# A change to a kernel

A Trainium2 kernel in raw Bass. Each change is traced through the code before it is run; then its result is given, and at the end why.

## The inputs

From the reference program:

~~~python
D_MODEL = 1024
BATCH = 1
SEQ = 512
DEPTH = 4
N_MIXERS = 3
N_A_LAYERS = (DEPTH + 2) // 3
N_B_LAYERS = (DEPTH + 1) // 3
N_C_LAYERS = DEPTH // 3
NORM_EPS = 1e-6
NEG_BIG = -1e30
LB_FLOOR = 1e-30
A_WIDTH = D_MODEL
A_HEAD_DIM = 128
A_HEADS = A_WIDTH // A_HEAD_DIM
A_CHUNK = 64
B_HEAD_DIM = 64
B_HEADS = D_MODEL // B_HEAD_DIM
B_WIDTH = B_HEADS * B_HEAD_DIM
DILATED_GROUPS = ((128, 1), (512, 4), (2048, 16))
B_N_GROUPS = len(DILATED_GROUPS)
ALIBI_MAX_EXP = 8.0
C_WIDTH = D_MODEL
C_CHUNK = 128
C_GROUPS = 8
C_GROUP_DIM = C_WIDTH // C_GROUPS
kernel_name = 'hybrid_hgrn2_dilated_gmlp'
_drawn_inputs = setup_inputs
def setup_inputs(seed: int = 0) -> dict:
    key = jax.random.key(seed)
    ks = jax.random.split(key, 16)
    nrm = jax.random.normal
    f32 = jnp.float32
    return {
        'x': nrm(ks[0], (BATCH, SEQ, D_MODEL), f32),
        'norm_w': 1.0 + 0.02 * nrm(ks[1], (DEPTH, D_MODEL), f32),
        'a_w_in': nrm(ks[2], (N_A_LAYERS, D_MODEL, 4 * A_WIDTH), f32) * D_MODEL ** -0.5,
        'a_lower_bounds': 0.1 * nrm(ks[3], (N_A_LAYERS, A_WIDTH), f32),
        'a_o_norm_w': 1.0 + 0.02 * nrm(ks[4], (N_A_LAYERS, A_HEAD_DIM), f32),
        'a_w_out': nrm(ks[5], (N_A_LAYERS, A_WIDTH, D_MODEL), f32) * A_WIDTH ** -0.5,
        'b_w_in': nrm(ks[6], (N_B_LAYERS, D_MODEL, (3 * B_N_GROUPS + 1) * B_WIDTH), f32) * D_MODEL ** -0.5,
        'b_q_norm_w': 1.0 + 0.02 * nrm(ks[7], (N_B_LAYERS, B_N_GROUPS, B_HEAD_DIM), f32),
        'b_k_norm_w': 1.0 + 0.02 * nrm(ks[8], (N_B_LAYERS, B_N_GROUPS, B_HEAD_DIM), f32),
        'b_w_out': nrm(ks[9], (N_B_LAYERS, B_WIDTH, D_MODEL), f32) * B_WIDTH ** -0.5,
        'c_w_in': nrm(ks[10], (N_C_LAYERS, D_MODEL, 3 * C_WIDTH), f32) * D_MODEL ** -0.5,
        'c_v_norm_w': 1.0 + 0.02 * nrm(ks[11], (N_C_LAYERS, C_WIDTH), f32),
        'c_v_norm_b': 0.02 * nrm(ks[12], (N_C_LAYERS, C_WIDTH), f32),
        'c_w_s': nrm(ks[13], (N_C_LAYERS, C_GROUPS, C_CHUNK, C_CHUNK), f32) * C_CHUNK ** -0.5,
        'c_b_s': 1.0 + 0.1 * nrm(ks[14], (N_C_LAYERS, C_GROUPS, C_CHUNK), f32),
        'c_w_out': nrm(ks[15], (N_C_LAYERS, C_WIDTH, D_MODEL), f32) * C_WIDTH ** -0.5,
    }
def setup_inputs(seed=0):
    import zlib
    import numpy as np
    out = dict(_drawn_inputs(seed))
    spreads = {}
    factors = {'a_lower_bounds': 8.0,
     'a_o_norm_w': 3.845,
     'b_q_norm_w': 8.0,
     'b_k_norm_w': 8.0,
     'c_v_norm_w': 8.0,
     'c_v_norm_b': 8.0}
    for name, (base, spread) in spreads.items():
        noise = np.random.default_rng([zlib.crc32(name.encode()), seed]).standard_normal(out[name].shape)
        drawn = base * np.exp(spread * noise) if base else spread * noise
        out[name] = __import__('jax').numpy.asarray(drawn.astype(out[name].dtype))
    for name, factor in factors.items():
        out[name] = (out[name] * factor).astype(out[name].dtype)
    return out
~~~

## The kernel

This version passes the check below. Parts that the changes do not touch are left out, as marked.

~~~python
from contextlib import ExitStack
import numpy as np
import concourse.bass as bass
from concourse import mybir
F32 = mybir.dt.float32
F32R = mybir.dt.float32r
U8 = mybir.dt.uint8
ALU = mybir.AluOpType
ACT = mybir.ActivationFunctionType
AX = mybir.AxisListType.X
P = 128
D = 1024
S = 512
KT = D // P
TT = S // P
HEADS = D // P
# ... lines 17 to 27 left out
WIDE = 4
NARROW = ((0, 0), (0, 1), (1, 0), (1, 1), (0, 2), (1, 2), (0, 3), (1, 3))
OUT_UNITS = WIDE + len(NARROW)
FINAL = tuple(WIDE + 1 + NARROW.index((1, t)) for t in range(4))
# ... lines 32 to 50 left out
LAYER_IN = (HEADS * A_CHUNKS, HEADS * B_CHUNKS, C_V_CHUNKS + C_UG_CHUNKS, HEADS * A_CHUNKS)
IN0 = [sum(LAYER_IN[:n]) + OUT_CHUNKS * n for n in range(4)]
OUT0 = [IN0[n] + LAYER_IN[n] for n in range(4)]
ACC_OF = (HEADS * A_CHUNKS, HEADS * B_BANKS, 4 * TT + C_UG_CHUNKS, HEADS * A_CHUNKS)
# ... lines 55 to 66 left out
    last = C_V_CHUNKS + C_UG_CHUNKS - 2
# ... lines 68 to 83 left out
    before = np.where(j >= i, j - i - P, MASKED)
# ... lines 85 to 93 left out
def build(nc, x, norm_w, a_w_in, a_lower_bounds, a_o_norm_w, a_w_out, b_w_in, b_q_norm_w, b_k_norm_w,
# ... lines 95 to 101 left out
    with ctx:
# ... lines 103 to 118 left out
        bound = sb("bound", [P, 5, 2, HEADS])
# ... lines 120 to 179 left out
        c_base, at = carve(at, HEADS, P)
        c_ones, at = carve(at, P)
        c_ws, at = carve(at, HEADS, P)
        c_wt, at = carve(at, HEADS, P)
        c_bs, at = carve(at, HEADS, P)
# ... lines 185 to 192 left out
        ps = [ctx.enter_context(nc.psum_tensor(f"ps{n}", [P, S], F32)) for n in (0, 1)]
        scores2 = ctx.enter_context(nc.psum_tensor("scores2", [P, 2 * S], F32))
        ps += [scores2[:, 0:S], scores2[:, S:2 * S]]
        ps += [ctx.enter_context(nc.psum_tensor(f"ps{n}", [P, S], F32)) for n in range(4, 8)]
        acc = ps[0:2]
        score = ps[2:4]
        turn = ps[4:6]
# ... lines 200 to 213 left out
        lo_done = sem("lo_done")
# ... lines 215 to 229 left out
        op_hi_set = sem("op_hi_set")
        op_lo_set = sem("op_lo_set")
        x_new = sem("x_new")
        out_ready = sem("out_ready")
# ... lines 234 to 288 left out
        w_copied = sem("w_copied")
# ... lines 290 to 295 left out
        mg_mul = sem("mg_mul")
# ... lines 297 to 332 left out
        def iterations(eng, body, peeled=0):
            body(0, 0, True, False, False)
            body(0, 1, True, True, False)
            with eng.Fori(1, HEADS // 2 - peeled) as j:
                body(j, 0, True, True, True)
                body(j, 1, True, True, True)
            for j in range(HEADS // 2 - peeled, HEADS // 2):
                body(j, 0, True, True, True)
                body(j, 1, True, True, True)
            body(HEADS // 2, 0, False, True, True)
            body(HEADS // 2, 1, False, False, True)
        def terms(a, b):
            return ((a[0], b[0]), (a[1], b[0]), (a[0], b[1]))
        def h_part(bufs, n, t, half):
            ks = slice(half * 4, half * 4 + 4)
            return bufs[1][:, t, ks] if n == 1 else bufs[0][:, ks, t * P:(t + 1) * P]
# ... lines 349 to 352 left out
            return buf[:].rearrange("p k (r a) -> p k r a", r=DIL[1])[:, :, :, 32 * t:32 * t + 32]
        def gathered(buf, t):
            return buf[:, t].rearrange("p k (r a) -> p k r a", r=DIL[1])
        def h_banks(n, t):
            if t == 1:
                return score
            if t == 2:
                return (obank, spare)
            return turn
        def keys_from(u):
            return P if u == 0 else 0
        def slot_half(bank, k):
            return bank[:, k * 2 * P:(k + 1) * 2 * P]
        def by_token(tokens):
            return tokens.rearrange("p (a r) -> p r a", r=DIL[1])
        def by_residue(bank):
            return bank[:].rearrange("p (r a) -> p r a", r=DIL[1])
        def tile_token(tokens):
            return tokens.rearrange("p (t a r) -> p t r a", t=TT, r=DIL[1])
        def tile_residue(tokens):
            return tokens.rearrange("p (r t a) -> p t r a", t=TT, r=DIL[1])
        def by_tile(bank):
# ... lines 375 to 380 stand in the diff
        def _(sp):
            def load(slot, src, n):
                if static(n):
                    if n >= RAW:
                        sp.wait_ge(lo_done, n - (RAW - 1))
                    sp.dma_start(raw[:, slot], src).then_inc(raw_landed[slot], 16)
                else:
                    split = sp.to_reg(n - (RAW - 1))
                    sp.dma_start(raw[:, slot], src).wait_op(lo_done, split, "sem-ge").then_inc(raw_landed[slot], 16)
            def load_columns(n0, w, cols):
                for c, col in enumerate(cols):
                    load((n0 + c) % RAW, columns(w, col), n0 + c)
            def load_layer(n, w, parts):
                per = len(parts)
                def body(j, par, proj, mix, end):
                    if proj:
                        for c, part in enumerate(parts):
                            if n == 0 and c < 2 and static(j) and j == 0 and par == 0:
                                continue
                            col = j * (2 * P) + (part * D + par * P)
                            if not static(col):
                                col = sp.snap(col)
# ... lines 403 to 409 left out
            for n in range(layers):
# ... lines 411 to 420 left out
                if n == 2:
# ... lines 422 to 424 left out
                    sp.dma_start(c_bs, c_b_s[0:1].to_broadcast([P, HEADS, P])).then_inc(s_cvec, 16)
                    load_columns(IN0[n], c_w_in[0], [D + c * P for c in range(C_V_CHUNKS)])
                    load_columns(IN0[n] + C_V_CHUNKS, c_w_in[0],
                                 [part * D + g * P for g in range(HEADS) for part in (0, 2)])
                load_columns(OUT0[n], w_out, [c * P for c in OUT_COLUMNS])
            for t in range(TT):
                for cols, units in ((slice(0, 768), FINAL[t] - 1), (slice(768, D), FINAL[t])) if t == TT - 1 else ((slice(0, D), FINAL[t]),):
                    sp.wait_ge(x_new, (layers - 1) * OUT_UNITS + units)
                    sp.dma_start(out[0, t * P:(t + 1) * P, cols], xt[:, t, cols]).then_inc(s_out, 16)
            sp.wait_ge(s_out, 16 * (TT + 1))
        @block.gpsimd
        def _(pool):
# ... lines 437 to 447 left out
            def layer_a(idx):
                H0 = HEADS * idx
# ... lines 450 to 474 left out
        def _(pe):
            def feature_step(bank, ring, k, tokens=slice(0, S)):
# ... lines 477 to 481 left out
            def token_step(bank, slots, k, t, tiled=False):
                if isinstance(slots, slice):
                    w = (w_hi[:, slots, k, :], w_lo[:, slots, k, :])
                else:
                    w = tuple(half[:, 0:2 * HALF].rearrange("p (h s) k c -> p h s k c", h=2)[:, :, 0:2, k, :]
                              for half in (w_hi, w_lo))
                if tiled:
                    h = (e_hi[:, t, k], e_lo[:, t, k])
                else:
                    h = (op_hi[:, k, t * P:(t + 1) * P], op_lo[:, k, t * P:(t + 1) * P])
                for p, (a, b) in enumerate(terms(h, w)):
                    last = nc.tensor.matmul(bank, a, b, start=(k == 0 and p == 0), stop=(k == KT - 1 and p == 2))
                return last
# ... lines 495 to 506 left out
                                                   xn[:, t % 2, kk * P:(kk + 1) * P], turned[:])
                    last.then_inc(xT_done, 1)
            def busy(count):
                for _ in range(count):
                    nc.tensor.matmul(acc[1][:, 0:P], zeros, zeros, start=True, stop=True)
            def spread_norm():
                for half in range(2):
                    nc.tensor.matmul((obank, spare)[half][:], ones_row, norm_row[:, half * S:(half + 1) * S],
                                     start=True, stop=True).then_inc(nrow_spread, 1)
            def opening():
                pe.wait_ge(zeros_set, 1)
                busy(4)
                pe.wait_ge(s_nrow, 16)
                spread_norm()
                transpose_x(0, 0)
                busy(2)
                transpose_x(0, 1)
                busy(9)
            def wide(n, k, tiles):
                pe.wait_ge(y_lo, KT * n + k + 1)
                if k == 0:
                    pe.wait_ge(lo_done, OUT0[n] + 4)
                for t in tiles:
# ... lines 530 to 544 stand in the diff
                if n:
                    transpose_x(n, 2)
                for c in range(2):
                    if n % 3 == 0:
                        pe.wait_ge(h_lo, 8 * n + 4)
                        if n:
                            pe.wait_ge(x_new, OUT_UNITS * n - 1 + c)
                        pe.wait_ge(lo_done, IN0[n] + c + 1)
                        for k in range(KT):
                            if n == 0 and c == 1 and k == KT // 2:
                                transpose_x(0, TT - 1)
                            feature_step(acc[c][:, 0:256], a_ring(0, c), k, slice(0, 256))
                    elif n == 2:
                        v_unit(n, 0, c)
                    else:
                        tile_unit(c, 0)
                    if c == 0:
                        transpose_x(n, 3 if n else 2)
                if n == 0:
                    pe.wait_ge(h_lo, 6)
                    pe.wait_ge(s_const, 16 * SMALL_CONSTANTS)
                    nc.tensor.transpose(spare[:, 0:40], vec_rows[:], ident[0:40, 0:40]).then_inc(s_vecT, 1)
                if n % 3 == 0:
                    pe.wait_ge(h_lo, 8 * n + 8)
            def tile_unit(t, part):
                cols = slice(part * 256, part * 256 + 256)
                pe.wait_ge(lo_done, IN0[1] + 2 + 2 * part)
                if part == 0:
                    pe.wait_ge(h_lo, 8 + 2 * t + 2)
                    pe.wait_ge(x_new, OUT_UNITS - 1 + t)
                for k in range(KT):
                    last = token_step(acc[t][:, cols], slice(part * HALF, part * HALF + 2), k, t, tiled=True)
                if part:
                    last.then_inc(acc_ready, 1)
            def v_unit(n, p, t):
                u = 4 * p + t
                bank = v_bank(u)
                if p == 0:
                    pe.wait_ge(lo_done, IN0[n] + 2)
                    pe.wait_ge(h_lo, 8 * n + 2 * t + 2)
                if u < 2:
                    pe.wait_ge(x_new, OUT_UNITS * n - 1 + u)
                elif u >= 4:
                    pe.wait_ge(gelu_done, u - 3)
                for k in range(KT):
                    last = token_step(bank, slice(p % 2 * HALF, p % 2 * HALF + 2), k, t)
                last.then_inc(acc_ready, 1)
            def layer_a(n, idx):
                H0 = HEADS * idx
                def body(j, par, proj, mix, end):
# ... lines 595 to 598 left out
                    def turn_v():
# ... lines 600 to 602 left out
                        for t in range(TT):
                            last = nc.tensor.transpose(turn[0][:, t * P:(t + 1) * P],
                                                       a_v[:, prev, t * P:(t + 1) * P], ident[:])
                        last.then_inc(vT_ready, 1)
                    def scores(g):
# ... lines 608 to 613 left out
                        cols, to = (slice(0, S), bank[:]) if g == 0 else (slice(S, S + 256), bank[:, 0:256])
                        nc.tensor.matmul(to, ones_sq, qk_hi[:, cols], start=True, stop=False)
                        last = nc.tensor.matmul(to, ones_sq, qk_lo[:, cols], start=False, stop=True)
                        last.then_inc(g_ready, 1)
                    def quad_scores(r):
# ... lines 619 to 622 left out
                        for t in range(TT):
                            tile = slice(t * P, (t + 1) * P)
# ... lines 625 to 636 left out
                    def states():
                        pe.wait_ge(kT_done, h + 1)
                        pe.wait_ge(vT_done, h + 1)
                        pe.wait_ge(sd_done, h * KEPT + KEPT)
                        for t in range(TT - 1):
                            last = nc.tensor.matmul(score[0][:, t * P:(t + 1) * P], a_kt[:, t], a_vt[:, t],
                                                    start=True, stop=True)
                        last.then_inc(kv_ready, 1)
# ... lines 645 to 656 left out
                    def turn_o():
# ... lines 658 to 660 left out
                        for t in range(TT):
                            last = nc.tensor.transpose(turn[1][:, t * P:(t + 1) * P], a_on[:, t], ident[:])
# ... lines 663 to 673 left out
                    last_proj = static(i) and i == HEADS - 1
                    def gate_bank(*ks):
                        for k in ks:
                            if k == 0:
                                pe.wait_ge(lo_done, chunk(IN0[n], len(A_PARTS), HEADS // 2 - 1, 1, 3) + 1)
                                pe.wait_ge(q_done, H0 + HEADS)
                            last = feature_step(acc[1][:], a_last_ring(1, 3), k)
# ... lines 681 to 684 left out
                    def first_tile(*ks):
                        for k in ks:
# ... lines 687 to 689 left out
                    def third_tile(*ks):
                        for k in ks:
                            wide(n, k, (2,))
                    def last_tile(*ks):
                        for k in ks:
                            if k == 0:
                                pe.wait_ge(sd_done, h * KEPT + KEPT)
                            wide(n, k, (3,))
                    def second_tile(*ks):
                        for k in ks:
                            if k == 0:
                                pe.wait_ge(gate_done, h + 1)
                            wide(n, k, (1,))
                    def second_half(*ks):
                        for k in ks:
                            wide(n, k, (2, 3))
                    if mix and not proj:
                        scores(0)
                        scores(1)
                        turn_v()
                        gate_bank(3, 4)
                        quad_scores(0)
                        gate_bank(5, 6, 7)
                        quad_scores(1)
                        first_tile(0, 1)
                        second_tile(0, 1)
                        first_tile(2)
                        second_tile(2)
                        first_tile(3)
                        second_tile(3)
                        quad_scores(2)
                        first_tile(4)
                        second_tile(4)
# ... lines 723 to 731 stand in the diff
                        second_tile(6)
                        second_half(3, 4)
                        return
                    steps = {}
                    if mix:
                        for g in range(2):
                            steps[g] = [lambda g=g: scores(g)]
                        steps[1].append(turn_v)
                        for r, at in ((0, 4), (1, 11), (2, 17)):
                            steps[at] = [lambda r=r: quad_scores(r)]
                        steps[21] = [turn_k]
                        steps[23] = [states]
                        steps[27] = [values]
                    if last_proj:
                        for k in range(3):
                            steps[24 + k] = [lambda k=k: gate_bank(k)]
                    if end:
                        steps.setdefault(3, []).append(turn_o)
                    if end and not mix:
                        for k in (KT - 3, KT - 2):
                            steps[3].append(lambda k=k: wide(n, k, (2, 3)))
                    for ks in range(len(A_PARTS) * KT):
                        c, k = divmod(ks, KT)
                        if proj and static(i) and i == 0 and c < 2:
                            last = feature_step(acc[c][:, 256:S], a_ring(par, c), k, slice(256, S))
                            if k == KT - 1:
                                last.then_inc(acc_ready, 1)
                        elif proj and not (last_proj and c == 3):
                            if k == 0:
                                pe.wait_ge(lo_done, chunk(IN0[n], len(A_PARTS), j, par, c) + 1)
                                bank_free(c)
                            last = feature_step(acc[c % 2][:], a_ring(par, c), k)
                            if k == KT - 1:
                                last.then_inc(acc_ready, 1)
                        for step in steps.get(ks, ()):
                            step()
                iterations(pe, body, peeled=1)
            def layer_b(n):
                def body(j, par, proj, mix, end):
# ... lines 771 to 774 left out
                    def turn_qk(b, h=h, later=later):
# ... lines 776 to 782 left out
                        elif later:
                            pe.wait_ge((w_copied, w_diff)[b], h)
                        for t in range(TT):
                            of = b_raw[:, g * 4 + t, part * P:(part + 1) * P] if b < 6 else b_vf[:, t * P:(t + 1) * P]
                            last = nc.tensor.transpose(turn[b % 2][:, t * P:(t + 1) * P], of, ident[:])
                        last.then_inc(qkT_ready, 1)
                    def scores(w):
# ... lines 790 to 794 left out
                        for k in range(2):
                            u = 2 * w + k
                            t = u % TT
                            tile = slice(t * P, (t + 1) * P)
                            for g in (1, 2) if stream else (0,):
                                for e in range(2):
                                    head = slice(e * 64, e * 64 + 64)
                                    if stream:
                                        to, keys = slice((g - 1) * P, g * P), tile
                                    else:
                                        to, keys = slice(keys_from(u), 2 * P), slice(max(t - 1, 0) * P, (t + 1) * P)
# ... lines 806 to 809 left out
                    def turn_p(w):
                        pe.wait_ge(p_done, h * B_SLOTS + (w + 1))
                        for e in range(2):
# ... lines 813 to 816 left out
                            for at in range(keys_from(w), 4 * P, P):
                                k, key = divmod(at, 2 * P)
                                last = nc.tensor.transpose(turn[e][:, at:at + P], b_s[w % 2][:, k, e, key:key + P], ident[:])
                            last.then_inc(pT_ready, 1)
                    def values(w):
# ... lines 822 to 828 left out
                        for at in range(keys_from(w), 4 * P, P):
# ... lines 830 to 832 left out
                            for e in range(2):
                                head = slice(e * 64, e * 64 + 64)
# ... lines 835 to 838 left out
                    def turn_lse():
# ... lines 840 to 842 left out
                        for stream in range(2):
                            for t in range(TT):
                                tile = slice(t * P, (t + 1) * P)
                                last = nc.tensor.transpose(turn[stream][:, tile], b_lse[:, stream, tile], ident[:])
# ... lines 847 to 857 left out
                    def first_half(*ks):
                        for k in ks:
                            if k == 0:
                                pe.wait_ge(vf_done, h + 1)
                                pe.wait_ge(bgate_done, h + 1)
                            wide(n, k, (0, 1))
                    def second_half(*ks):
                        pe.wait_ge(s_biased, h * B_SLOTS + B_SLOTS)
                        for k in ks:
                            wide(n, k, (2, 3))
                    if mix and not proj:
                        scores(0)
                        turn_qk(2)
                        turn_qk(3)
                        first_half(0)
                        turn_qk(4)
                        scores(1)
                        turn_qk(5)
                        first_half(1, 2)
                        turn_qk(6)
                        first_half(3)
                        turn_p(0)
                        scores(2)
                        first_half(4)
                        turn_p(1)
                        values(0)
# ... lines 884 to 894 stand in the diff
                        values(3)
                        second_half(4, 5, 6)
                        return
                    steps = {}
                    if mix:
                        for b in range(B_TURNS):
                            steps.setdefault(QK_TURNS[b], []).append(lambda b=b: turn_qk(b))
                        for s in range(B_SLOTS + 2):
                            at = steps.setdefault(SLOT_AT[s], [])
                            if s < B_SLOTS:
                                at.append(lambda w=s: scores(w))
                            if s >= 2:
                                at.append(lambda w=s - 2: values(w))
                            if 1 <= s <= B_SLOTS:
                                at.append(lambda w=s - 1: turn_p(w))
                        steps[57] = [turn_lse]
                    if static(i) and i == HEADS - 1:
                        steps[74] = [lambda: turn_qk(0, i, True)]
                        steps[77] = [lambda: turn_qk(1, i, True)]
                    begin = 0
                    if static(i) and i == 0:
                        for t in range(2):
                            tile_unit(t, 1)
                        begin = 2 * KT
                    for ks in range(begin, B_BANKS * KT):
                        v, k = divmod(ks, KT)
                        if proj:
                            bank = acc[v % 2]
                            if k == 0:
                                upto = {0: 3, V0_BANK: 4, V0_BANK + 1: 8, GATE_BANK: 9}
                                if v in upto:
                                    pe.wait_ge(lo_done, chunk(IN0[n], len(B_PARTS), j, par, upto[v]) + 1)
# ... lines 927 to 935 left out
                            else:
                                last = token_step(bank[:], None if v < V0_BANK else slice(3, 7), k,
# ... lines 938 to 940 left out
                            elif v == B_BANKS - 1 and static(i) and i == HEADS - 1:
                                last.then_inc(h_free, 1)
                        for step in steps.get(ks, ()):
                            step()
                iterations(pe, body, peeled=1)
            def layer_c(n):
                def turn_weights():
                    pe.wait_ge(cw_masked, 1)
                    pe.wait_ge(h_lo, 8 * n + 8)
                    for g in range(HEADS):
                        last = nc.tensor.transpose(turn[g // 4][:, g % 4 * P:(g % 4 + 1) * P], c_ws[:, g], ident[:])
                    last.then_inc(cwT_ready, 1)
                def weight_sums():
                    pe.wait_ge(cwT_done, 1)
                    pe.wait_ge(c_ones_done, 1)
                    for half in range(2):
                        last = nc.tensor.matmul(turn[half][:], c_ones, c_wt[:, half * 4:half * 4 + 4],
# ... lines 958 to 968 left out
                for p in range(LAYER_IN[n] // 2):
                    if p < 4:
                        pe.wait_ge(lo_done, IN0[n] + 2 * p + 2)
# ... lines 972 to 978 left out
                    for c in range(2):
                        pe.wait_ge(lo_done, IN0[n] + 2 * p + c + 1)
# ... lines 981 to 986 left out
                        for k in range(KT):
                            last = feature_step(acc[c][:], c_ring(2 * p + c), k)
# ... lines 989 to 991 left out
                for g in range(5, HEADS):
# ... lines 993 to 1006 left out
        def _(act):
# ... lines 1008 to 1017 left out
            def split_out(n, chunks):
                for c in chunks:
                    at = OUT0[n] + c
# ... lines 1021 to 1025 left out
            def square(n, t):
                if n == 0:
                    act.wait_ge(s_x[t], 16)
                else:
                    act.wait_ge(x_new, OUT_UNITS * (n - 1) + FINAL[t])
# ... lines 1031 to 1053 left out
            def norm(n):
# ... lines 1055 to 1057 left out
                for t in range(TT):
# ... lines 1059 to 1063 left out
                    if n == 1 and t == 2:
                        act.wait_ge(out_ready, OUT_UNITS - 1)
# ... lines 1066 to 1071 left out
            def set_hi(t):
                if t == 0:
                    act.wait_ge(out_ready, OUT_UNITS)
# ... lines 1075 to 1083 left out
            def split_y(n, k):
                act.wait_ge(y_done, KT * n + k + 1)
                nc.scalar.activation(op_hi[:, k], y[:, k], ACT.Copy).then_inc(y_hi, 1)
            def output_chunks(n):
                act.wait_ge(out_ready, OUT_UNITS * n + WIDE)
# ... lines 1089 to 1091 left out
            def layer_a(n, idx):
                H0, A0, per = HEADS * idx, ACC0[n], len(A_PARTS)
                def body(j, par, proj, mix, end):
# ... lines 1095 to 1097 left out
                    def gate_sigmoid():
# ... lines 1099 to 1101 left out
                        nc.scalar.activation(a_sig[:, 1], acc[1][:], ACT.Sigmoid).then_inc(g_act, 1)
                    def freed_y(*ks):
                        for k in ks:
                            act.wait_ge(h_free, (KT - 1) * (2 * idx) + k + 1)
                            split_y(n, k)
                    if mix and proj:
                        gate_sigmoid()
                    if mix:
# ... lines 1110 to 1112 left out
                        nc.scalar.activation(a_vt, turn[0][:].rearrange("p (t c) -> p t c", t=TT),
# ... lines 1114 to 1120 left out
                    last_proj = static(i) and i == HEADS - 1
# ... lines 1122 to 1128 left out
                    if proj:
                        if static(i) and i == 0:
                            if n:
                                act.wait_ge(out_ready, OUT_UNITS * n)
                        else:
                            act.wait_ge(acc_ready, i * 4 + A0)
                        ring = a_last_ring if static(i) and i == HEADS - 1 else a_ring
# ... lines 1136 to 1141 left out
                        nc.scalar.activation(a_t[:, par, 0:S], acc[0][:], ACT.Sigmoid)
                        nc.scalar.activation(a_sig[:, 2], acc[0][:], ACT.Sigmoid, scale=-1.0).then_inc(f_act, 1)
# ... lines 1144 to 1148 left out
                        nc.scalar.activation(a_sig[:, 0], acc[1][:], ACT.Sigmoid).then_inc(q_act, 1)
# ... lines 1150 to 1170 left out
                    if proj:
# ... lines 1172 to 1174 left out
                        nc.scalar.activation(a_v[:, par], acc[0][:], ACT.Copy).then_inc(v_act, 1)
# ... lines 1176 to 1186 left out
            def layer_b(n):
                B0, per = ACC0[n], len(B_PARTS)
                def body(j, par, proj, mix, end):
# ... lines 1190 to 1193 left out
                    def qk_out(b, h=h, later=later):
# ... lines 1195 to 1199 left out
                        of, to = turn[b % 2][:], b_qk[:, b]
                        if g < 2 and static(h) and h == 0:
                            of, to = by_tile(turn[b % 2]), (tile_token, tile_residue)[g](to)
                        elif g == 0:
                            of, to = by_residue(turn[b % 2]), by_token(to)
                        nc.scalar.activation(to, of, ACT.Copy, scale=vec[:, col:col + 1]).then_inc(qkT_done, 1)
                    def v_out():
# ... lines 1207 to 1209 left out
                        nc.scalar.activation(b_v0, turn[0][:].rearrange("p (t c) -> p t c", t=TT),
# ... lines 1211 to 1221 left out
                    def p_out(w):
# ... lines 1223 to 1226 left out
                        nc.scalar.activation(b_pt[:, 0, first:], turn[0][:, first:], ACT.Copy).then_inc(pT_act, 1)
# ... lines 1228 to 1232 left out
                    def weight_copy():
# ... lines 1234 to 1236 left out
                        nc.scalar.activation(b_w, turn[0][:], ACT.Copy).then_inc(w_copied, 1)
# ... lines 1238 to 1250 left out
                    def unit(u):
                        bank = acc[UNIT_BANK[u] % 2]
# ... lines 1253 to 1264 left out
                    def group0_v():
# ... lines 1266 to 1268 left out
                        nc.scalar.activation(by_token(b_vf), by_residue(acc[0]), ACT.Copy).then_inc(vf_done, 1)
                    def gate():
# ... lines 1271 to 1273 left out
                        nc.scalar.activation(by_token(b_g[:, par]), by_residue(acc[1]), ACT.Copy).then_inc(bgate_done, 1)
                    def roots(units=B_UNITS, of=slice(0, 3 * TT * 4)):
# ... lines 1276 to 1284 left out
                    def freed_y(k):
                        act.wait_ge(h_free, KT + k)
                        split_y(n, k)
# ... lines 1288 to 1314 left out
                    def next_chunk(c):
                        act.wait_ge(acc_ready, i * B_BANKS + (B0 + (V0_BANK if c < 2 else GATE_BANK)))
                        if static(i) and i == HEADS - 1:
# ... lines 1318 to 1321 left out
                    if proj:
# ... lines 1323 to 1339 left out
                        if static(i) and i == HEADS - 1:
                            plan.append((40.1, lambda: roots(TT, slice(0, 32))))
                            plan.append((73.5, lambda: roots(B_UNITS, slice(32, 48))))
# ... lines 1343 to 1355 left out
                    if static(i) and i == HEADS - 1:
# ... lines 1357 to 1363 left out
            def layer_c(n):
                C0 = ACC0[n]
                def weights_out():
                    act.wait_ge(cwT_ready, 1)
                    for half in range(2):
                        last = nc.scalar.activation(c_wt[:, half * 4:half * 4 + 4],
                                                    turn[half][:].rearrange("p (g c) -> p g c", g=4), ACT.Copy)
# ... lines 1371 to 1378 left out
                for p in range(LAYER_IN[n] // 2):
                    def next_pair():
                        before = C0 + (4 * p if p <= 4 else 16 + 2 * (p - 4))
                        if p == 0:
                            act.wait_ge(out_ready, OUT_UNITS * n)
# ... lines 1384 to 1405 left out
                    gelu(16 + g, acc[0][:], S)
# ... lines 1407 to 1409 left out
                    nc.scalar.activation(c_g[:, 0], acc[1][:], ACT.Sigmoid).then_inc(cg_act, 1)
                for k in range(KT - 1):
                    split_y(n, k)
# ... lines 1413 to 1418 left out
            for n in range(layers):
# ... lines 1420 to 1427 left out
                split_y(n, KT - 1)
                output_chunks(n)
        @block.vector
        def _(dve):
            def split_lo(slot, ring, n):
                dve.wait_ge(hi_done, n + 1)
                nc.vector.tensor_tensor(w_lo[:, ring], raw[:, slot], w_hi[:, ring].bitcast(F32),
                                        ALU.subtract).then_inc(lo_done, 1)
            def split_lo_chunk(n0, per, j, par, c, rings):
                split_lo(landed(n0, per, j, par, c)[0], rings(par, c), chunk(n0, per, j, par, c))
            def split_lo_out(n, c):
                split_lo((OUT0[n] + c) % RAW, OUT_RING[c], OUT0[n] + c)
            def split_lo_first(n, c):
                split_lo((IN0[n] + c) % RAW, first_ring(c), IN0[n] + c)
            def scale(n, t):
# ... lines 1443 to 1449 left out
                for half in range(2):
                    cols = slice(half * 512, (half + 1) * 512)
                    if n == 0 and t == 0:
                        dve.wait_ge(nrow_spread, half + 1)
                    weight = (obank, spare)[half][:] if n == 0 and t < 2 else norm_b[:, cols]
                    nc.vector.scalar_tensor_tensor(xn[:, t % 2, cols], xt[:, t, cols], stat[:, 8 + t:9 + t],
# ... lines 1456 to 1462 left out
                scale(0, 2)
                split_lo_first(0, 1)
                scale(0, 3)
                h_lo_parts(0, 2)
                h_lo_parts(0, 3)
            def h_lo_part(n, t, half, at):
                dve.wait_ge(h_hi, 8 * n + at + 1)
                nc.vector.tensor_tensor(h_part(lo_bufs, n, t, half), turned_part(n, t, half),
                                        h_part(hi_bufs, n, t, half).bitcast(F32), ALU.subtract).then_inc(h_lo, 1)
            def set_lo(t):
                dve.wait_ge(out_ready, OUT_UNITS)
                dve.wait_ge(h_lo, 8 + 2 * t + 2)
                nc.vector.tensor_copy(spread(op_lo, t), gathered(e_lo, t)).then_inc(op_lo_set, 1)
            def h_lo_parts(n, t):
                for half in range(2):
                    h_lo_part(n, t, half, 2 * t + half)
            def split_y(n, k):
                dve.wait_ge(y_hi, KT * n + k + 1)
                nc.vector.tensor_tensor(op_lo[:, k], y[:, k], op_hi[:, k].bitcast(F32),
                                        ALU.subtract).then_inc(y_lo, 1)
            def residual(n):
                def add(u):
                    if u < WIDE:
# ... lines 1486 to 1492 stand in the diff
                    add(u)
                    if u == WIDE:
                        split_lo_out(n, OUT_CHUNKS - 1)
                    if n + 1 < layers and u in (WIDE + 1, WIDE + 2):
                        split_lo_first(n + 1, u - WIDE - 1)
                    if n == 0 and u == WIDE + 6:
                        split_lo_first(1, 2)
                    if n + 1 < layers and u in (7, 8, 9, 11):
                        t = (7, 8, 9, 11).index(u)
                        scale(n + 1, t)
                        if n == 0 and t == 3:
                            split_lo_first(1, 3)
                        if t:
                            h_lo_parts(n + 1, t - 1)
                if n + 1 < layers:
                    if n == 0:
                        set_lo(0)
                    h_lo_parts(n + 1, TT - 1)
                    if n == 0:
                        set_lo(1)
            def bounds():
                steps = [0]
                def step(ins):
# ... lines 1516 to 1538 left out
            def layer_a(n, idx):
                H0 = HEADS * idx
# ... lines 1541 to 1544 left out
                def body(j, par, proj, mix, end):
# ... lines 1546 to 1549 left out
                    def gate():
                        dve.wait_ge(g_act, h + 1)
                        nc.vector.tensor_tensor(a_gate[:, prev], acc[1][:], a_sig[:, 1], ALU.mult).then_inc(gate_done, 1)
# ... lines 1553 to 1566 left out
                    def query():
                        dve.wait_ge(q_act, i + (H0 + 1))
                        nc.vector.tensor_tensor(a_q[:, par], acc[1][:], a_sig[:, 0], ALU.mult).then_inc(q_done, 1)
# ... lines 1570 to 1653 left out
                    def o_norm(of):
                        dve.wait_ge(oroot_done, of + 1)
                        nc.vector.reciprocal(a_ss[:, 2], a_ss[:, 1]).then_inc(rs_done, 1)
                        dve.wait_ge(rs_done, of + 1)
                        if not static(of) or of > H0:
                            dve.wait_ge(oT_ready, of)
                        nc.vector.tensor_tensor(a_on, obank[:].rearrange("p (t c) -> p t c", t=TT),
                                                a_ss[:, 2].unsqueeze(2).to_broadcast([P, TT, P]),
                                                ALU.mult).then_inc(on_done, 1)
                    def into_y():
                        dve.wait_ge(oT_ready, h)
                        nc.vector.scalar_tensor_tensor(y[:, i - 2], turn[1][:], vec[:, 16 + idx:17 + idx],
                                                       a_gate[:, par], ALU.mult, ALU.mult).then_inc(y_done, 1)
                    last_proj = static(i) and i == HEADS - 1
                    ring = a_last_ring if last_proj else a_ring
                    if mix and not proj:
                        move_queries(0)
                        far_queries(0)
                        farthest_queries(0)
                        dve.wait_ge(o_ready, h)
                        taken(0)
                        keep_own()
                        taken(1)
# ... lines 1677 to 1682 stand in the diff
                            dve.wait_ge(s_mask, 16)
                        if later:
                            dve.wait_ge(o_ready, h)
                        taken(0)
                        far_queries(0)
                        keep_own()
                        taken(1)
                        kept(1)
                        farthest_queries(0)
                        keep_pairs()
                        gate()
                    if proj:
                        split_lo_chunk(IN0[n], len(A_PARTS), j, par, 2, ring)
                    if end and not (mix and not proj):
                        into_y()
                    for r in range(len(QUADS)):
                        if mix:
                            taken(2 + r)
                            kept(2 + 3 * r)
                            move_queries(2 * r + 1)
                            keep_quad(r, 1)
                            moved(2 * r + 2)
                            kept(3 + 3 * r)
                            move_queries(2 * r + 2)
                            keep_quad(r, 2)
                            kept(4 + 3 * r)
                            if r + 1 < len(QUADS):
                                far_queries(r + 1)
                            elif proj:
                                query()
                            else:
                                o_norm(h - 1)
                            keep_quad(r, 3)
                            if r + 1 < len(QUADS):
                                farthest_queries(r + 1)
                        if proj:
                            if r == 0:
                                split_lo_chunk(IN0[n], len(A_PARTS), j, par, 3, ring)
                                if last_proj:
                                    split_lo_out(n, 0)
                            if r == 1:
                                forget()
                                decays((0, 1, 2))
                            if r == 2:
                                if not mix:
                                    query()
                                decays((3, 4))
# ... lines 1730 to 1736 stand in the diff
                                split_y(n, 3)
                            if r == 1:
                                o_squares(h - 1)
                                split_y(n, 4)
                                split_y(n, 5)
                            if r == 2:
                                into_y()
                    if proj:
                        products()
                        decays((5, 6))
                    if proj:
                        pair_products()
                    if mix:
                        carry()
                    if proj:
                        split_products()
                    if mix and not proj:
                        split_y(n, 6)
                        for c in (4, 5, 6):
                            split_lo_out(n, c)
                    if last_proj:
                        split_lo_out(n, 1)
                    elif proj:
# ... lines 1760 to 1765 left out
            def layer_b(n):
                B0 = ACC0[n]
                dve.wait_ge(s_dist, 16)
                def body(j, par, proj, mix, end):
# ... lines 1770 to 1773 left out
                    def unit(u):
                        bank = acc[UNIT_BANK[u] % 2]
# ... lines 1776 to 1794 left out
                    def invert(at=0, of=slice(0, 3 * TT * 4)):
# ... lines 1796 to 1803 left out
                    def bias(w):
# ... lines 1805 to 1808 left out
                        for e in range(2):
                            dve.wait_ge(s_ready, h * 8 + (2 * w + e + 1))
                            for g in (1, 2) if stream else (0,):
                                to = slice((g - 1) * P, g * P) if stream else slice(0, 2 * P)
# ... lines 1813 to 1835 left out
                    def normalise(w):
                        of, p = slice(4 * w, 4 * w + 4), b_s[w % 2]
# ... lines 1838 to 1850 left out
                    def p_out(w):
# ... lines 1852 to 1855 left out
                        nc.vector.tensor_copy(b_pt[:, 1, first:], turn[1][:, first:]).then_inc(pT_dve, 1)
# ... lines 1857 to 1865 left out
                    def weight_difference():
                        dve.wait_ge(lseT_ready, h * 2 + 2)
                        dve.wait_ge(w_copied, h + 1)
                        nc.vector.tensor_tensor(by_token(b_w), by_residue(turn[1]), by_token(b_w),
# ... lines 1870 to 1886 left out
                    if mix and not proj:
                        bias(0)
                        peak(0)
                        split_y(n, 3)
# ... lines 1891 to 1893 left out
                        split_y(n, 4)
# ... lines 1895 to 1898 left out
                        split_y(n, 5)
# ... lines 1900 to 1904 left out
                        split_y(n, 6)
# ... lines 1906 to 1916 left out
                    if proj:
# ... lines 1918 to 1925 left out
                        if static(i) and i == HEADS - 1:
                            plan.append((41, lambda: invert(0, slice(0, 32))))
                            plan.append((41.1, lambda: norm_qk((0, 1))))
                            plan.append((74.0, lambda: invert(1, slice(32, 48))))
# ... lines 1930 to 1949 left out
                    if static(i) and i == HEADS - 1:
                        for k in range(3):
                            plan.append((79 + k / 10, lambda k=k: split_y(n, k)))
# ... lines 1953 to 1955 left out
            def layer_c(n):
                nc.vector.memset(c_ones, 1.0).then_inc(c_ones_done, 1)
                dve.wait_ge(s_cvec, 48)
                nc.vector.tensor_tensor(c_ws, c_ws, causal.unsqueeze(1).to_broadcast([P, HEADS, P]),
                                        ALU.mult).then_inc(cw_masked, 1)
                def bases():
                    dve.wait_ge(c_sums_ready, 1)
                    for g in range(HEADS):
                        last = nc.vector.scalar_tensor_tensor(c_base[:, g], turn[g // 4][:, g % 4 * P:(g % 4 + 1) * P],
# ... lines 1965 to 2019 left out
                for g in range(HEADS):
# ... lines 2021 to 2024 left out
                    for of in range(2):
                        if g + 1 < HEADS:
# ... lines 2027 to 2033 left out
                    gelu(16 + g, acc[0][:], S, y[:, g], meanwhile)
                    if g == HEADS - 1:
# ... lines 2036 to 2038 left out
                    nc.vector.tensor_tensor(c_g[:, 1], c_g[:, 0], acc[1][:], ALU.mult).then_inc(cgate_done, 1)
# ... lines 2040 to 2042 left out
                    if g == HEADS - 1:
                        for k in (0, 1):
                            split_y(n, k)
                    if g >= 3:
                        gated(g - 3)
                for g, k in ((5, 2), (6, 3), (7, 4)):
                    split_y(n, k)
                    gated(g)
                for k in (5, 6):
                    split_y(n, k)
# ... lines 2053 to 2059 left out
            for n in range(layers):
# ... lines 2061 to 2066 left out
                split_y(n, KT - 1)
# ... lines 2068 to 2084 left out
~~~

## The check

Each version is built for the chip and then run in the instruction-level simulator with its race detector on. The run must end, and the outputs must be finite and agree with the reference within bounds. A version can fail by a data race, a semaphore race, a deadlock, NaN or inf, wrong values, a read of memory that it has not written, or a refusal by the build. The simulator fills memory that was never written with NaN and refuses most reads of bytes that still belong to an earlier tile.

## Change 1, to the kernel above

~~~diff
--- before.py
+++ after.py
@@ -375,6 +375,8 @@
             return bank[:].rearrange("p (t r a) -> p t r a", t=TT, r=DIL[1])
         def wide_bank(n, t):
             return acc[t] if t < 2 else ((obank, spare) if n == 2 else score)[t - 2]
+        def narrow_bank(n, u):
+            return turn[0] if u == WIDE and n != 2 else acc[u % 2]
         def v_bank(u):
             return (acc[0], acc[1], score[0], score[1])[u % 4][:, 0:256]
         @block.sync
@@ -530,15 +532,26 @@
                     last = token_step(wide_bank(n, t)[:], None, k, t)
                     if k == KT - 1:
                         last.then_inc(out_ready, 1)
+            def narrow(n, u, ks):
+                b, t = NARROW[u - WIDE]
+                for k in ks:
+                    last = token_step(narrow_bank(n, u)[:, 0:256], (slice(2, 6, 3), slice(4, 7, 2))[b], k, t)
+                    if k == KT - 1:
+                        last.then_inc(out_ready, 1)
             def output_projection(n):
+                ahead = KT - 1 if n != 2 else 0
+                if ahead:
+                    pe.wait_ge(lo_done, OUT0[n] + 6)
+                    if n == 1:
+                        pe.wait_ge(w_copied, HEADS)
+                    narrow(n, WIDE, range(ahead))
                 wide(n, KT - 1, range(TT))
                 for u, (b, t) in enumerate(NARROW, WIDE):
                     if t == 0:
                         pe.wait_ge(lo_done, OUT0[n] + 6 + 2 * b)
-                    pe.wait_ge(x_new, OUT_UNITS * n + (u - WIDE + 1 if u < WIDE + 2 else u - 1))
-                    for k in range(KT):
-                        last = token_step(acc[u % 2][:, 0:256], (slice(2, 6, 3), slice(4, 7, 2))[b], k, t)
-                    last.then_inc(out_ready, 1)
+                    if u > WIDE or not ahead:
+                        pe.wait_ge(x_new, OUT_UNITS * n + (u - WIDE + 1 if u < WIDE + 2 else u - 1))
+                    narrow(n, u, range(ahead if u == WIDE else 0, KT))
                     if n + 1 < layers and u in (8, 9):
                         transpose_x(n + 1, u - 8)
             def lead_in(n):
@@ -723,9 +736,10 @@
                         first_tile(5)
                         turn_k()
                         second_tile(5)
+                        states()
+                        last_tile(0)
                         turn_o()
-                        states()
-                        last_tile(0, 1, 2)
+                        last_tile(1, 2)
                         values()
                         third_tile(0, 1, 2)
                         first_tile(6)
@@ -884,11 +898,11 @@
                         scores(3)
                         first_half(5)
                         values(1)
+                        second_half(0)
                         turn_p(2)
-                        second_half(0)
+                        second_half(1)
                         values(2)
                         first_half(6)
-                        second_half(1)
                         turn_p(3)
                         second_half(2, 3)
                         turn_lse()
@@ -1486,7 +1500,7 @@
                         t, cols, of = u, slice(0, 512), wide_bank(n, u)[:]
                     else:
                         b, t = NARROW[u - WIDE]
-                        cols, of = slice(512 + b * 256, 768 + b * 256), acc[u % 2][:, 0:256]
+                        cols, of = slice(512 + b * 256, 768 + b * 256), narrow_bank(n, u)[:, 0:256]
                     dve.wait_ge(out_ready, OUT_UNITS * n + u + 1)
                     nc.vector.tensor_tensor(xt[:, t, cols], xt[:, t, cols], of, ALU.add).then_inc(x_new, 1)
                 for u in range(OUT_UNITS):
@@ -1677,6 +1691,7 @@
                         kept(1)
                         keep_pairs()
                         split_lo_out(n, 2)
+                        split_y(n, 0)
                     elif mix:
                         move_queries(0)
                         if static(h) and h == 0:
@@ -1730,7 +1745,6 @@
                         if mix and not proj:
                             if r == 0:
                                 split_lo_out(n, 3)
-                                split_y(n, 0)
                                 split_y(n, 1)
                                 gate()
                                 split_y(n, 2)
~~~

### Trace

1. The hunks, in order.
   - Hunk 1 adds `narrow_bank(n, u)`: `turn[0]` (ps[4]) for `u == WIDE` (4) with `n != 2`, else `acc[u % 2]`.
   - Hunk 2 splits the narrow units into `narrow(n, u, ks)`. For n = 0, 1, 3 it runs k = 0..6 of unit 4 before `wide(n, 7, ...)`, with waits on `lo_done` and, for n = 1, `w_copied`. Unit 4 loses its `x_new` wait.
   - Hunk 3 (PE, layer A tail) puts `states()` and `last_tile(0)` before `turn_o()`.
   - Hunk 4 (PE, layer B tail) puts `second_half(0)` before `turn_p(2)` and `second_half(1)` before `values(2)`.
   - Hunk 5 (vector residual) reads unit 4 from `narrow_bank`.
   - Hunks 6 and 7 (vector, layer A tail) move `split_y(n, 0)` from the r == 0 block to just after `split_lo_out(n, 2)`.

2. Bank and shape of unit 4. `NARROW[0]` is (0, 0), so b = 0, t = 0. The weights are `slice(2, 6, 3)`, that is ring slots 2 and 5; `w_hi[:, slots, k, :]` feeds a 256-column output in `turn[0][:, 0:256]`. `start` is set only at k = 0, p = 0, and `stop` only at k = 7, p = 2. The group stays open across `wide(n, 7, range(4))`, which writes acc[0], acc[1], score[0], score[1]. The PSUM page says a first_mm clears only its own 2 KiB bank, and ps[4] is another bank. The accumulated sum is not cleared.

3. Do the operands of k = 0..6 exist? `token_step` reads `op_hi[:, k, 0:128]` and `op_lo`, covered by `y_lo`. `wide(n, 6, ...)` must have waited for `y_lo` >= KT*n + 7 earlier on PE. In layer A's tail `second_tile(6)` calls `wide(n, 6, (1,))`; layer B ends with `second_half(4, 5, 6)`. Each waits before the projection begins, so k <= 6 are split. For k = 7, `wide(n, 7)` waits `y_lo` >= KT*n + 8 before `narrow(n, 4, range(7, 8))`. Closed.

4. Weights: the added wait is `lo_done >= OUT0[n] + 6`. The old text waited the same value at t == 0, b = 0: `OUT0[n] + 6 + 2 * b`. It still runs later for u = 4 and is harmless. Does the earlier wait deadlock? For layer A, `split_lo_out` of 4, 5, 6 follows `split_y(n, 6)` on the vector queue: chunks 0..6 give OUT0 + 7. These need raw slots, landed data and ACT's `hi_done`, not the last `wide`. `split_y(n, KT - 1)` follows, and no vector instruction before it needs `wide(n, 7)`. `residual` comes after. For layer B the vector lines at 1900-1916 are left out, so where chunk 5 is split is unseen. Any vector split before `split_y(n, 7)` closes it; ones placed in `residual` show only `split_lo_out(n, OUT_CHUNKS - 1)`. Chunk OUT_CHUNKS-1 is in residual at u == WIDE; all others are split before. With `OUT0 + 6 + 2 * 1` = OUT0 + 8 the requirement for b = 1, OUT_CHUNKS is 8, so chunks 0..6 precede the residual. ACT's `output_chunks(n)` waits `out_ready >= OUT_UNITS * n + WIDE`, then its chunks; chunk 7 fits that split. Whether it also holds chunk 5 or 6 is in left-out lines 1089-1091, but the vector queue splits chunk 6 before the residual in layer A, so its hi half must precede there. Vector order is strict FIFO, so `lo_done` does not depend on `out_ready`. No cycle in layer A.

5. Is `turn[0]` free at the layer A start? In the tail PE writes turn[0] by `turn_v`; `turn_k`'s bank is not printed. Reader: ACT's `a_vt` copy (`vT_done`). `states()` waits `kT_done >= h + 1` and `vT_done >= h + 1` on PE, ahead of the projection. `turn_o` writes turn[1], read by `into_y`; that is a different bank. Any other reader of turn[0] after `kT_done` is not printed. Closed for n = 0 and 3 on printed lines.

6. Layer B: turn[0] is written last by `turn_lse` (stream 0) and read by `weight_copy`, `activation(b_w, turn[0][:]).then_inc(w_copied, 1)`. `w_copied` counts one per head; `weight_difference` waits `w_copied >= h + 1`, so the last head gives 8 = HEADS. The added wait is HEADS. `w_copied` is not shared with other layers, since layer B runs once. The added write is ordered behind the last read. Does weight_copy depend on PE later than here? It follows `turn_lse`, already issued. Closed.

7. After unit 4, who next writes turn[0]? The next layer's `transpose_x(n + 1, u - 8)` at u = 8 and 9. `h_banks(n, t)` returns `turn` for t = 0 and 3, `score` for t = 1. At u = 8 `transpose_x(n + 1, 0)` writes turn[0] and turn[1]. Is vector's read of unit 4 ordered before it? Loop u = 8 waits `x_new >= OUT_UNITS * n + u - 1` = 12n + 7, so seven adds, units 0..6, are done on vector; unit 4 is the fifth. Closed. `OUT_UNITS` is 12, matching.

8. The dropped `x_new` wait at u = 4 was >= 12n + 1, protecting acc[0] from wide unit 0's reader. Unit 5 uses acc[1] and waits 12n + 2: units 0 and 1 added. Unit 6 uses acc[0] and waits 12n + 5. Previously that protected unit 4 in acc[0]; now acc[0]'s last reader is unit 0. Unit 7 waits 12n + 6 for unit 5's acc[1]. For n = 2, `ahead` = 0, the wait stays, `narrow_bank` gives acc[0]. Closed. The last reading, in `lead_in`, of acc[0] waits 12n - 1 + c, adds of unit 10 at least.

9. Does the residual on vector see the right order of `out_ready`? Unit 4 increments only at k = 7, after the four wide increments, so count 5 is unit 4. Vector waits 12n + u + 1 = 12n + 5. Matches.

10. Hunk 3: `last_tile(0)` is `wide(n, 0, (3,))`, writing score[1] with `start`. It waits `sd_done >= h * KEPT + KEPT`, exactly as before, and `states()` writes score[0]. Is anything reading score[1] between? Moving ahead of `turn_o` only removes `turn_o`'s unseen waits (`on_done`). In the old order, `turn_o` before `states`, its wait on `on_done` came after `oroot_done`. Does `states` rely on it? score[0]'s last vector readers are covered by `sd_done`, the wait printed in `states`. Does `turn_o` now miss its place? It writes turn[1]; `turn_k` sits before both. Vector: `o_norm(h - 1)` sits in r == 2, `into_y` after it, no wait for `kv_ready` until `carry()`, which comes after. ACT may wait `kv_ready` anywhere; PE supplies it earlier now. `states` needs `kT_done` and `vT_done`; ACT may serve kT after the root, without needing `oT_ready`, except where unseen. Vector's `sd_done` at KEPT comes from `keep_quad(2, 3)`; in r == 2 `o_norm(h - 1)` precedes `keep_quad(r, 3)`. `o_norm` waits `oT_ready >= of`, with of = h - 1, the transpose of an earlier head, already issued. So `sd_done` does not need this `turn_o`. No cycle.

11. Hunk 6: `split_y(n, 0)` moves earlier on vector and waits `y_hi >= KT*n + 1` from ACT. ACT's `freed_y` waits `h_free >= 7 * 2 * idx + k + 1` from PE, whose first increments come from `gate_bank`, ending with k = 3..6 in the tail. Index k = 0 needs `h_free` +1: `gate_bank(0)` is issued at step 24 of the last projection head, before the tail. ACT's place for `freed_y(0)` is left out. PE's `gate_bank(0)` waits `q_done >= H0 + HEADS`, given in the last projection's r = 2 `query()`, before the tail on vector. The write to op_lo[:, 0] follows the h tiles being read; `h_free` orders that for both halves. Vector now blocks before `taken(2)`; PE's `first_tile(0)` waits on `y_lo` and `gate_done`, so earlier is only safer, provided ACT does not wait on later vector work first.

12. Hunk 4: `wide(n, 0..1, (2, 3))` for n = 1 writes score[0] and score[1]. `second_half` waits `s_biased >= h * 8 + B_SLOTS`, covering the bias reads of all slots, including `scores(3)`, which precedes on PE. `b` in slots: `s_ready` counts 8 per head with two per slot w, so slots run w = 0..3 and `values(3)` matches. Does vector reach the last `bias` without `turn_p(2)`? Bias(3) needs `scores(3)`, and `b_s[w % 2]` of slot 3 shares slot 1's buffer, freed by `turn_p(1)`, already issued. If vector's hidden order places bias(3) after something needing `turn_p(2)`, such as `p_out(2)`, it would be a cycle. The old text already held `turn_p(2)` before `second_half(0)`, so this new order is not closed by printed lines. Pipelining in SLOT order (`scores(s)` before `turn_p(s - 1)`) suggests bias(3) precedes p_out(2). `second_half(1)` needs `y_lo` 1 only, already met by `first_half(1, 2)`.

13. Forecast: the riskiest new access is PE's early write of `turn[0]`, closed by `states()`'s `kT_done`/`vT_done` waits in layer A and by `w_copied >= HEADS` in layer B. The open places are the vector order around bias(3), and ACT's place for `freed_y(0)`; either would give a hang, yet nothing printed points to one. A pass is expected.

Verdict before the run: it passes the check (chance of passing: 80 in 100).

### Result

The version passed the check.

## Why change 1 passed

A near version failed with a data race:

~~~text
PsumBankConflict: PSUM bank conflict (core 0): PE WRITE(ps4) and the earlier Activation READ(ps4) both use PSUM bank 4, partitions 0-31, and nothing orders them: the earlier instruction is Activation instruction #636 and engine PE is only synchronized with Activation instructions through #635.
Prior Instruction I-9665 : ACT Activation wait:S[mg_mul]>=7 out=[dt.float32@scratch_set+4096:[[17072, 128], [1, 512]]] in=[dt.float32@ps4_set:[[512, 128], [1, 512]], 0, 1, 0] func=ActivationFunctionType.Copy  update:S[w_copied]++1
[cut]
~~~

From that version to this one:

~~~diff
--- before.py
+++ after.py
@@ -543,4 +543,6 @@
                 if ahead:
                     pe.wait_ge(lo_done, OUT0[n] + 6)
+                    if n == 1:
+                        pe.wait_ge(w_copied, HEADS)
                     narrow(n, WIDE, range(ahead))
                 wide(n, KT - 1, range(TT))
~~~

The riskiest change is unit 4's new bank: `narrow_bank` gives `turn[0]` (ps4), and `narrow(n, WIDE, range(ahead))` now runs before `wide(n, KT - 1, range(TT))`. In layer B that bank still holds the last `turn_lse` result, which ACT reads in `nc.scalar.activation(b_w, turn[0][:], ACT.Copy).then_inc(w_copied, 1)`.

`pe.wait_ge(w_copied, HEADS)` orders PE behind that read. The semaphore rises once per head, so 8 means the last head's copy has finished.

The near version lacks exactly this wait. Its message names PE's write to ps4 against the ACT copy that updates `w_copied`, instruction #636, with PE synchronized only through #635. None of PE's other waits, `lo_done` included, reached that copy. The PSUM page of the Trainium skill gives the rule: two engines on one bank and quadrant must be ordered by a semaphore.

The kernel before the change put unit 4 in `acc[0]` and next wrote `turn[0]` in `transpose_x` at u = 8, after `x_new` had shown seven adds. In layers 0 and 3 `states()` waits for `kT_done` and `vT_done`. Unit 4's own reader uses the same `narrow_bank` and finishes before u = 8. Layer 2 keeps the old bank and its `x_new` wait.

On a chip. No chip run of this version is shown, and a pass in the simulator leaves that open.

The trace in hindsight. The forecast was right. Step 6 decided it: the last `turn[0]` reader is `weight_copy`, and `w_copied` reaches 8. Some details are wrong. Step 11 says "`first_tile(0)` waits on `y_lo` and `gate_done`"; the printed `gate_done` wait is in `second_tile`, and `first_tile`'s own waits are left out. Step 12 says "needs `y_lo` 1 only"; `wide(1, 1, ...)` waits for 8 + 1 + 1 = 10, and `second_half` also waits for `s_biased`. Step 12 also gives the `s_biased` wait as `h * 8 + B_SLOTS`; the printed line is `h * B_SLOTS + B_SLOTS`, and with the four slots that the step itself counts, `h * B_SLOTS` is 4 per head, not 8. None of these alters the finding. Steps 4, 5, 10, 11 and 12 rest partly on left-out lines: chunk 5's place in layer B, `turn_k`'s bank, other ACT waits, `freed_y(0)` and the last bias. The pass settles the doubts about a hang and a race for the simulator.

To carry over. When a PE write moves earlier into a different PSUM bank, find that bank's last reader on another engine in each layer that takes the path, and check that a PE wait printed before the write covers that reader's final count.
